# A change to a kernel

A Trainium2 kernel in raw Bass. Each change is traced through the code before it is run; then its result is given, and at the end why.

## The inputs

From the reference program:

~~~python
D_MODEL = 2048
BATCH = 1
SEQ = 256
DEPTH = 1
DEC_BATCH = 8
DEC_SEQ = 4
PAST_LEN = 256
PAGE_SIZE = 128
HEAD_DIM = 128
N_HEADS = D_MODEL // HEAD_DIM
H_A = N_HEADS // 2
H_M = N_HEADS - H_A
W_A = H_A * HEAD_DIM
W_M = H_M * HEAD_DIM
MIX_WIDTH = W_A + W_M
QK_M = 2 * W_M
N_IN = 3 * W_A + H_A + QK_M + 2 * W_M + 2 * H_M
D_FF = 128 * ((8 * D_MODEL // 3 + 127) // 128)
CONV_W = 4
MLSTM_CHUNK = 64
Q_BLOCK = 128
EPS = 1e-6
ATTN_SCALE = HEAD_DIM ** -0.5
kernel_name = 'fox_mlstm_parallel_heads_macaron_step'
~~~

The reference program's inputs, by name, type and shape:

~~~text
x_prompt: float32 [1, 256, 2048]
x_sample: float32 [8, 4, 2048]
cache_k: float32 [1, 20, 128, 8, 128]
cache_v: float32 [1, 20, 128, 8, 128]
cache_logf: float32 [1, 20, 128, 8]
state_conv: float32 [1, 8, 3, 2048]
state_C: float32 [1, 8, 8, 128, 128]
state_n: float32 [1, 8, 8, 128]
state_m: float32 [1, 8, 8]
page_table: int32 [8, 2]
g_ffn1: float32 [1, 2048]
w1_gate: float32 [1, 2048, 5504]
w1_up: float32 [1, 2048, 5504]
w1_down: float32 [1, 5504, 2048]
g_mix: float32 [1, 2048]
w_in: float32 [1, 2048, 7192]
b_fox_f: float32 [1, 8]
b_m_i: float32 [1, 8]
b_m_f: float32 [1, 8]
conv_w: float32 [1, 4, 2048]
conv_b: float32 [1, 2048]
g_q: float32 [1, 128]
g_k: float32 [1, 128]
g_out_a: float32 [1, 8, 128]
g_out_m: float32 [1, 8, 128]
w_out: float32 [1, 2048, 2048]
g_ffn2: float32 [1, 2048]
w2_gate: float32 [1, 2048, 5504]
w2_up: float32 [1, 2048, 5504]
w2_down: float32 [1, 5504, 2048]
~~~

## The kernel

This version passes the check below. Parts that the changes do not touch are left out, as marked.

~~~python
from contextlib import ExitStack
import concourse.bass as bass
from concourse import mybir
from concourse.alu_op_type import AluOpType as ALU
F32 = mybir.dt.float32
F32R = mybir.dt.float32r
I32 = mybir.dt.int32
ACT = mybir.ActivationFunctionType
AX = mybir.AxisListType
P = 128
D = 2048
KD = D // P
# ... lines 13 to 56 left out
def build(nc, A, O):
# ... lines 58 to 75 left out
    ident, ones = t_("ident", [P, P]), t_("ones", [P, P])
# ... lines 77 to 107 left out
    ps = ctx.enter_context(nc.psum_tensor("ps", [P, NBANK, 512], F32))
# ... lines 109 to 198 left out
    small_loaded, pool_const = sem("small_loaded"), sem("pool_const")
# ... lines 200 to 218 left out
    wg, wu, wd = ([tiles_of(A[f"w{n}_{kind}"]) for n in (1, 2)] for kind in ("gate", "up", "down"))
    wi, wo = tiles_of(A["w_in"]), tiles_of(A["w_out"])
    @block.sync
    def _(sp):
# ... lines 223 to 336 left out
    def _(pool):
        nc.gpsimd.memset(ones[:, :], 1.0).then_inc(pool_const, 1)
        nc.gpsimd.memset(ident[:, :], 0.0).then_inc(pool_const, 1)
        pool.wait_ge(pool_const, 2)
        nc.gpsimd.affine_select(out=upper[:, :], in_=ones[:, :], compare_op=ALU.is_ge, fill=0.0, base=0,
                                pattern=[[1, P]], channel_multiplier=-1)
        nc.gpsimd.affine_select(out=lower[:, :], in_=ones[:, :], compare_op=ALU.is_ge, fill=0.0, base=0,
                                pattern=[[-1, P]], channel_multiplier=1)
        nc.gpsimd.affine_select(out=block4[:, :].rearrange("p (b t) -> p b t", t=TS),
                                in_=ones[0:SM, 0:SM].rearrange("p (b t) -> p b t", t=TS), compare_op=ALU.is_ge,
                                fill=0.0, base=0, pattern=[[-TS, NB], [0, TS]], channel_multiplier=1)
        nc.gpsimd.affine_select(out=ident[:, :], in_=ident[:, :], compare_op=ALU.not_equal, fill=1.0, base=0,
                                pattern=[[-1, P]], channel_multiplier=1).then_inc(pool_const, 1)
        pool.wait_ge(pool_const, 3)
        nc.gpsimd.affine_select(out=block4[:, :].rearrange("p (b t) -> p b t", t=TS),
                                in_=block4[:, :].rearrange("p (b t) -> p b t", t=TS), compare_op=ALU.is_ge,
                                fill=0.0, base=TS - 1, pattern=[[TS, NB], [0, TS]],
                                channel_multiplier=-1).then_inc(pool_const, 1)
        nc.gpsimd.affine_select(out=strip[:, :], in_=ones[:, 0:4], compare_op=ALU.is_ge, fill=0.0, base=0,
                                pattern=[[-SM, 4]], channel_multiplier=1).then_inc(pool_const, 1)
        pool.wait_ge(pool_const, 5)
        nc.gpsimd.affine_select(out=strip[:, :], in_=strip[:, :], compare_op=ALU.is_ge, fill=0.0, base=SM - 1,
                                pattern=[[SM, 4]], channel_multiplier=-1).then_inc(pool_const, 1)
# ... lines 360 to 415 left out
        pool.wait_ge(sem("n_rows_ready"), 2)
# ... lines 417 to 435 left out
    def _(act):
# ... lines 437 to 449 left out
        def split_groups(g, n, after, last=False):
# ... lines 451 to 553 left out
        def natural_copy(dst, bank, i, made, name):
            t, half, n = i // 2, i % 2, TT[i // 2][1]
            act.wait_ge(sem(made), i + 1)
            nc.scalar.copy(dst[0:n, t, half * 512:half * 512 + 512], ps[0:n, bank, :]).then_inc(sem(name), 1)
# ... lines 558 to 700 left out
    def _(dve):
# ... lines 702 to 725 left out
        def head_norm(j, x, gain):
            dve.wait_ge(sem("spread_done"), j + 1)
            bank = j % 2 + (6 if j < 2 * H else 1)
            return lambda out: nc.vector.scalar_tensor_tensor(out, x, gain, ps[:, bank, 0:T], ALU.mult, ALU.mult)
# ... lines 730 to 748 left out
        def first_group(i, g):
# ... lines 750 to 766 left out
            if i == 0:
# ... lines 768 to 770 left out
                dve.wait_ge(pool_const, 6)
# ... lines 772 to 858 left out
        dve.wait_ge(pool_const, 4)
# ... lines 860 to 1180 left out
        dve.wait_ge(sem("kmsT_done"), 2)
        dve.wait_ge(sem("qw_ready"), 1)
        for i in range(2):
            ins = nc.vector.tensor_tensor(
                qn[:, :, halves[i]].rearrange("p h (b t) -> p h b t", t=TS),
                qw[:, :, i, halves[i]].rearrange("p h (b t) -> p h b t", t=TS),
                n0T[:, 32 * i:32 * (i + 1)].rearrange("p (b h) -> p h b", h=H).unsqueeze(3).to_broadcast([P, H, 4, TS]),
                ALU.mult)
        ins.then_inc(sem("qn_ready"), 1)
        dve.wait_ge(sem("ws_exp"), 1)
        dve.wait_ge(sem("ws_scores"), 1)
        nc.vector.tensor_tensor(Ws[:, :, :], Ws[:, :, :], ps[0:SM, 7, 0:256].rearrange("p (h s) -> p h s", h=H),
                                ALU.mult).then_inc(sem("ws_ready"), 1)
        for h in range(H):
            dve.wait_ge(sem("dC_done"), h + 1)
            dve.wait_ge(sem("qC_done"), h + 1)
            for b in range(NB):
                x, c = C_ring[h % 4][:, b, :], TS * b + TS - 1
                ins = nc.vector.scalar_tensor_tensor(x, x, s_all[:, h, 0, c:c + 1],
                                                     ps[:, 3 + b % 4, b // 4 * HD:(b // 4 + 1) * HD], ALU.mult, ALU.add)
            ins.then_inc(sem("C_new"), 1)
            if h >= 2:
                dve.wait_ge(sem(f"Cp_stored{h % 2}"), 16 * (h // 2))
            nc.vector.tensor_copy(Cp[:, h % 2, :], ps[:, 3, 256:256 + HD]).then_inc(sem("Cp_ready"), 1)
            nc.vector.tensor_copy(n_new[:, 0, h:h + 1], ps[:, 3, 256 + HD:257 + HD])
            nc.vector.tensor_copy(kmn[:, 0, h * HD:(h + 1) * HD], ps[:, 4, 256:256 + HD]).then_inc(sem("state_out"), 1)
            if h + 1 < H:
                weights(h + 1)
        dve.wait_ge(sem("num_sample"), 1)
        nc.vector.tensor_copy(vm[:, :, TP:T], ps[:, 5, 0:256].rearrange("p (h s) -> p h s", h=H)).then_inc(sem("h_sample"), 1)
        dve.wait_ge(sem("sum_done"), SUM_Y + H)
        nc.vector.tensor_copy(counts[0:SM, :], ps[0:SM, 7, 0:TP])
        nc.vector.tensor_copy(counts[SM:2 * SM, P:TP], ps[SM:2 * SM, 7, P:TP])
        nc.vector.tensor_copy(counts[2 * SM:3 * SM, :], ps[2 * SM:3 * SM, 7, 0:TP]).then_inc(sem("counts_ready"), 1)
        dve.wait_ge(sem("nT_done"), 1)
        nc.vector.tensor_copy(n_rows[:, 0, :], ps[0:NB * H, 0, 0:HD]).then_inc(sem("n_rows_ready"), 1)
        nc.vector.tensor_copy(n_rows[0:H, 1, :], ps[0:H, 0, HD:2 * HD]).then_inc(sem("n_rows_ready"), 1)
        dve.wait_ge(sem("counts_summed"), 1)
        dve.wait_ge(sem("sum_done"), SUM_Y + H + 1)
        pieces = ((slice(0, TP), ps[0:H, 1, 0:TP], ps[0:H, 2, 0:TP]), (slice(TP, T), ps[0:H, 6, 0:SM], ps[0:H, 6, 64:64 + SM]))
        for c, den_h, sum_h in pieces:
            ins = nc.vector.scalar_tensor_tensor(ws_row[:, c], den_h, -1.0, em_row[:, c], ALU.mult, ALU.max)
        link(ins)
        for c, den_h, sum_h in pieces:
            ins = nc.vector.tensor_tensor(ws_row[:, c], den_h, ws_row[:, c], ALU.max)
        link(ins)
        link(nc.vector.reciprocal(ws_row[:, :], ws_row[:, :]))
        link(nc.vector.tensor_tensor(r_row[:, :], ws_row[:, :], ws_row[:, :], ALU.mult))
        dve.wait_ge(sem("sum_done"), SUM_Y + 2 * H + 1)
        for c, den_h, sum_h in pieces:
            nc.vector.tensor_tensor(xt[0:H, 1, c], sum_h, r_row[:, c], ALU.mult)
        link(nc.vector.tensor_copy(xt[0:H, 0, :], ps[0:H, 3, 0:T]))
        for b in range(4):
            dve.wait_ge(sem(f"C_stored{b}"), 16 * (H // 4))
        for b in range(2):
            dve.wait_ge(sem(f"Cp_stored{b}"), 16 * (H // 2))
        link(rsqrt_mean(3, root, rs[0:H, :, :], xt[0:H, :, :], xt[0:H, :, :], HD))
        link(nc.vector.tensor_tensor(root[:, 1, :], root[:, 1, :], ws_row[:, :], ALU.mult))
        parts(root, *root_parts).then_inc(sem("root_ready"), 1)
        for j in range(KD + 1):
            if j < KD:
                if j >= 2:
                    dve.wait_ge(sem("xn_ready"), 32 + j - 1)
                src = (ya if j < H else vm)[:, j % H, :]
                gain = vecs[:, (V_GA if j < H else V_GM) + j % H:(V_GA if j < H else V_GM) + j % H + 1]
                if j == H:
                    dve.wait_ge(sem("gated"), H + 1)
                ins = head_norm(2 * H + j, src, gain)(xt[:, j % 2, :])
                ins.then_inc(sem("xn_tmp"), 1)
            if j >= 1:
                operand_lo(j - 1, y_hi, y_lo)
        first_half(groups["out"], 1.0)
        last_half(2, groups["out"], 1.0, groups["gu1c"].width)
        dve.wait_ge(out_stored, 12 * 16)
        swiglu(1)
        for i in range(12):
            if i % 2 == 1:
                dve.wait_ge(sem("y_rows_done"), i + 1)
                t, n = TT[i // 4]
                nc.vector.tensor_copy(y_rows[0:n, t, (i % 4) * 512:(i % 4 + 1) * 512], ps[0:n, i % 4, :]).then_inc(sem("y_rows_ready_v"), 1)
# ... lines 1261 to 1266 stand in the diff
                pe.wait_ge(w_lo_ready, (turn0 + kt) * SLOTS + (2 * pair + 2))
                pe.wait_ge(x_ready[0], kt * SLOTS + (x_ready[1] + slots[-1] + 1))
                for b, c in enumerate(g.tiles):
                    if first and pair == 0:
                        pe.wait_ge(banks_free, gi * NBANK + (b + 1))
                    out = ps[:, b, 0:T]
                    for s in slots:
                        hi, lo, k = w_hi[:, s, c:c + P], w_lo[:, s, c:c + P], kt * SLOTS + s
                        mm(out, hi, x_hi[:, k, :], start=first and pair == 0 and s == slots[0], stop=False)
                        mm(out, hi, x_lo[:, k, :], start=False, stop=False)
                        ins = mm(out, lo, x_hi[:, k, :], start=False, stop=last and pair == 1 and s == slots[-1])
                    if b == len(g.tiles) - 1:
                        ins.then_inc(w_used, 1)
                    elif last and pair == 1:
                        ins.then_inc(bank_done, 1 if b < len(g.tiles) - 2 else NBANK + 1 - len(g.tiles))
                    if between:
                        between(2 * kt + pair, b)
        def group_products(g, i, x_hi, x_lo, x_ready):
            turn0, gi = i * g.turns + g.turn, i + g.index
            turn_products(g, turn0, gi, 0, x_hi, x_lo, True, False, x_ready)
            with pe.Fori(1, g.turns - 1) as kt:
                turn_products(g, turn0, gi, kt, x_hi, x_lo, False, False, x_ready)
            turn_products(g, turn0, gi, g.turns - 1, x_hi, x_lo, False, True, x_ready)
        def first_group(i, g, x_hi, x_lo, x_ready):
            turn_products(g, g.turn, g.index, 0, x_hi, x_lo, True, False, x_ready)
            with pe.Fori(1, g.turns - 1) as kt:
                turn_products(g, g.turn, g.index, kt, x_hi, x_lo, False, False, x_ready)
            if i == 0:
                pe.wait_ge(small_loaded, 16 * 16)
                tr(ps[:, 6, 0:P], vec_rows[:, 0, :], ident[:, :])
                tr(ps[:, 6, P:P + 18], vec_rows[0:18, 1, :], ident[0:18, 0:18])
                mm(ps[:, 6, 160:162], spread[:, :], block4[:, 0:2 * TS:TS], start=True, stop=True)
                mm(ps[:, 6, 192:224], spread[:, :], ident[0:SM, 0:SM], start=True, stop=True).then_inc(sem("vecT_done"), 1)
            pe.wait_ge(banks_free, NBANK + g.index * NBANK)
            pe.wait_ge(sem("x_added"), (KD - 1) * (i + 1))
            mm(ps[:, 7, 0:T], ones[:, :], x_acc, start=True, stop=True).then_inc(sem("x_summed"), 1)
            turn_products(g, g.turn, g.index, g.turns - 1, x_hi, x_lo, False, True, x_ready)
        def groups_products(g, count, x_hi, x_lo, x_ready):
            if count == 1:
                group_products(g, 0, x_hi, x_lo, x_ready)
            else:
                with pe.Fori(0, count) as i:
                    group_products(g, i, x_hi, x_lo, x_ready)
        def sums(i, bank, stop_start):
            pe.wait_ge(sem("sq_ready"), i + 1)
            mm(ps[:, bank, 0:T], ones[:, :], sq_ring[i % 4], start=stop_start[0],
               stop=stop_start[1]).then_inc(sem("sum_done"), 1)
        def spread_row(out, h, parts, start=True, stop=True):
            n = parts[0].shape[0]
            mm(out, sel[0:n, h, :], parts[0], start=start, stop=False)
            return mm(out, sel[0:n, h, :], parts[1], start=False, stop=stop)
        def head_sums(i0, bank, heads):
            for j in heads:
                pe.wait_ge(sem("sq_ready"), i0 + j + 1)
                mm(ps[0:H, bank + j // H, 0:T], one_hot[:, j % H, 0:H], sq_ring[(i0 + j) % 4], start=j % H == 0,
                   stop=j % H == H - 1).then_inc(sem("sum_done"), 1)
        def head_spread(bank, used, used0, n):
            pe.wait_ge(sem("root_ready"), n + 1)
            for j in range(2 * H):
                if j >= 2:
                    pe.wait_ge(sem(used), used0 + j - 1)
                spread_row(ps[:, bank + j % 2, 0:T], j % H, [x[:, j // H, :] for x in root_parts]).then_inc(
                    sem("spread_done"), 1)
        def swiglu(n):
            x, hid = mem[n]["x"], mem[n]["hid"]
            xr, hr = (sem("xn_ready"), 48 * n), sem("hid_ready")
            first_group(2 * n, groups[f"gu{n}c"], *x, xr)
            groups_products(groups[f"gu{n}a"], 5, *x, xr)
# ... lines 1335 to 1343 stand in the diff
                pe.wait_ge(sem("xT_copied"), t - 6)
            for r, n in TT:
                ins = tr(ps[:, 1 + t % 7, r * P:r * P + n], x_rows[0:n, r, t * P:(t + 1) * P], ident[0:n, 0:n])
                if t == 0 and r == 0:
                    ins.then_inc(w_used, 2)
            ins.then_inc(sem("xT_done"), 1)
        swiglu(0)
        g = groups["in_a"]
        xr = (sem("xn_ready"), 16)
        first_group(1, g, xm_hi, xm_lo, xr)
        lf = lambda t, kind, n=P: LF[0:n, t, kind * H:(kind + 1) * H]
        def gates():
            pe.wait_ge(sem("w_gates_split"), 1)
            for k in range(KD):
                out = ps[0:3 * H, 6, 0:T]
                mm(out, w_gates_hi[:, k, :], xm_hi[:, k, :], start=k == 0, stop=False)
                mm(out, w_gates_hi[:, k, :], xm_lo[:, k, :], start=False, stop=False)
                ins = mm(out, w_gates_lo[:, k, :], xm_hi[:, k, :], start=False, stop=k == KD - 1)
            ins.then_inc(sem("gates_done"), 1)
        def gates_to_columns():
            pe.wait_ge(sem("gates_row_ready"), 1)
            for t, n in TT:
                ins = tr(ps[0:n, 7, t * 3 * H:(t + 1) * 3 * H], gates_row[:, t * P:t * P + n], ident[0:3 * H, 0:3 * H])
            ins.then_inc(sem("gates_t_done"), 1)
        def k_spread(h):
            if h == 0:
                pe.wait_ge(sem("root_ready"), 1)
            if h >= 2:
                pe.wait_ge(sem("qk_normed"), h - 1)
            spread_row(ps[:, 6 + h % 2, 0:T], h, [x[:, 1, :] for x in root_parts]).then_inc(sem("spread_done"), 1)
        def q_spread(h):
            pe.wait_ge(sem("qk_normed"), H + h - 1)
            if 4 <= h < 6:
                pe.wait_ge(sem("kn_ready"), h + 1)
            spread_row(ps[:, 6 + h % 2, 0:T], h, [x[:, 0, :] for x in root_parts]).then_inc(sem("spread_done"), 1)
        def k_natural(i):
            (t, n), half = TT[i // 2], i % 2
            if i < 2:
                pe.wait_ge(sem("qk_normed"), H + 3 + i)
            else:
                pe.wait_ge(sem("kn_ready"), i - 1)
            for j in range(4):
                ins = tr(ps[0:n, 6 + i % 2, j * P:(j + 1) * P], ka[:, 4 * half + j, t * P:t * P + n], ident[:, :])
            ins.then_inc(sem("kT_done"), 1)
        def c_sums():
            pe.wait_ge(sem("qk_normed"), 2 * H - 1)
            mm(ps[0:H, 6, 0:P], lf(0, 0), neg_upper[:, :], start=True, stop=True)
            mm(ps[0:H, 6, P:TP], lf(0, 0), neg_ones[:, :], start=True, stop=False)
            mm(ps[0:H, 6, P:TP], lf(1, 0), neg_upper[:, :], start=False, stop=True).then_inc(sem("c_done"), 1)
        def beside_g1(step, b):
            if step == 1 and b == 5:
                gates()
            if step == 2 and b == 5:
                gates_to_columns()
            if step >= 5 and b == 5:
                head_sums(SUM_QK, 6, range(2 * step - 10, 2 * step - 8))
        def beside_g2(step, b):
            if step == 0 and b == 5:
                pe.wait_ge(sem("lf_ready"), 1)
            if 2 <= step <= 4 and b == 5:
                head_sums(SUM_QK, 6, range(2 * step + 2, 2 * step + 4))
        def beside_g3(step, b):
            if step == 0 and b == 5:
                head_sums(SUM_QK, 6, range(12, 2 * H))
            if step == 3:
                k_spread(b)
            if step == 4 and b < 2:
                k_spread(6 + b)
            if step == 4 and b >= 2:
                q_spread(b - 2)
            if step == 5:
                k_natural(b)
            if step == 6 and b < 4:
                q_spread(4 + b)
            if step == 6 and b == 4:
                c_sums()
        for i, beside in ((1, beside_g1), (2, beside_g2), (3, beside_g3)):
            for kt in range(g.turns):
                turn_products(g, g.turn + i * g.turns, g.index + i, kt, xm_hi, xm_lo, kt == 0, kt == g.turns - 1, xr, beside)
        pe.wait_ge(banks_free, NBANK + G_M * NBANK)
# ... lines 1424 to 1427 left out
                    pe.wait_ge(sem(read), i + 1)
                for j in range(4):
                    ins = tr(ps[0:n, bank0 + i, j * P:(j + 1) * P], src(4 * half + j, t * P, n), ident[:, :])
                ins.then_inc(sem(made), 1)
        pe.wait_ge(sem("neg_c_ready"), 1)
        natural(lambda h, c, n: ya[:, h, c:c + n], 2, "vT_done")
        pe.wait_ge(sem("vn_ready"), 6)
        def scores(h):
            if h >= 2:
                pe.wait_ge(sem("s_masked"), h - 1)
            for q, c0, c1 in ((0, 0, P), (1, P, 384)):
                out, n = ps[:, h % 2, c0:c1], c1 - c0
                mm(out, qa[:, h, q * P:(q + 1) * P], ka[:, h, 0:n], start=True, stop=False)
                ins = spread_row(out, h, [x[:, 0:n] for x in neg_c_parts], start=False)
            ins.then_inc(sem("s_done"), 1)
        def probs_t(h):
            pe.wait_ge(sem("p_ready"), h + 1)
            if h >= 2:
                pe.wait_ge(sem("pt_ready"), h - 1)
            for c in range(3):
                ins = tr(ps[:, 2 + h % 2, c * P:(c + 1) * P], Sm[:, h % 2, c * P:(c + 1) * P], ident[:, :])
            ins.then_inc(sem("pt_done"), 1)
        def values(h):
            pe.wait_ge(sem("pt_ready"), h + 1)
            if h >= 1:
                pe.wait_ge(sem("ya_ready"), h)
            mm(ps[:, 4, 0:TP], vn[:, 0, h * HD:(h + 1) * HD], PT[:, h % 2, 0:TP], start=True, stop=True)
            mm(ps[:, 4, P:TP], vn[:, 1, h * HD:(h + 1) * HD], PT[:, h % 2, TP:384], start=False, stop=True,
               skip_group_check=True).then_inc(sem("o_done"), 1)
        def keys_t(p):
            pe.wait_ge(sem(f"page_loaded{p % 3}"), 16 * (p // 3 + 1))
            if p >= 1:
                pe.wait_ge(sem("kpT_lo"), p)
                pe.wait_ge(sem("kpT_hi"), p)
            for half in range(2):
                for i in range(4):
                    c = (4 * half + i) * HD
                    ins = tr(ps[:, 5 + 2 * half, i * P:(i + 1) * P], page[:, p % 3, c:c + HD], ident[:, :])
                ins.then_inc(sem("kpT_done"), 1)
        def page_scores(p):
            b, c = p // NPG, p % NPG
            pe.wait_ge(sem("kpT_lo"), p + 1)
            pe.wait_ge(sem("kpT_hi"), p + 1)
            pe.wait_ge(sem("qz_ready"), b + 1)
            for h in range(H):
                r, col = h % 4 * SM, h // 4 * 256 + c * P
                ins = mm(ps[r:r + SM, 6, col:col + P], qz[:, b % 2, h * SM:(h + 1) * SM],
                         kpT[:, p % 2, h * HD:(h + 1) * HD], start=p == 0 and h < 4,
                         stop=True, skip_group_check=True)
            ins.then_inc(sem("sT_done"), 1)
        scores(0)
        for h in range(H):
            keys_t(2 * h)
            if h + 1 < H:
                scores(h + 1)
            page_scores(2 * h)
            probs_t(h)
            keys_t(2 * h + 1)
            if h >= 1:
                values(h - 1)
            page_scores(2 * h + 1)
        values(H - 1)
        for h in range(H):
            r = h % 4 * SM
            ins = mm(ps[r:r + SM, 5, h // 4 * SM:(h // 4 + 1) * SM], qa[:, h, TP:T], ka[:, h, TP:T], start=h < 4,
                     stop=True, skip_group_check=True)
        ins.then_inc(sem("sT_done"), 1)
        pe.wait_ge(sem("nl_ready"), 1)
        add = dict(start=False, stop=True, skip_group_check=True)
        for g2 in range(2):
            r = slice(g2 * P, (g2 + 1) * P)
            o0, o1 = ps[:, 6, g2 * 256:g2 * 256 + P], ps[:, 6, g2 * 256 + P:(g2 + 1) * 256]
            mm(o0, nl_past[:, 0, r], upper[:, :], **add)
            mm(o1, nl_past[:, 0, r], ones[:, :], **add)
            mm(o1, nl_past[:, 1, r], upper[:, :], **add)
        for g2 in range(2):
            r = slice(g2 * P, (g2 + 1) * P)
            o2 = ps[:, 5, g2 * SM:(g2 + 1) * SM]
            mm(o2, nl_past[:, 0, r], ones[:, 0:SM], **add)
            mm(o2, nl_past[:, 1, r], ones[:, 0:SM], **add)
# ... lines 1508 to 1513 stand in the diff
            tr(ps[:, 0, 256 + g2 * P:256 + (g2 + 1) * P], Ps[:, g2, P:2 * P], ident[:, :])
            ins = tr(ps[0:SM, 1, g2 * P:(g2 + 1) * P], Ps[:, g2, 2 * P:T], ident[:, :])
        ins.then_inc(sem("sample_pT"), 1)
        pe.wait_ge(sem("sample_pT_ready"), 2)
        for h in range(H):
            r = h % 4 * SM
            mm(ps[r:r + SM, 2, h // 4 * HD:(h // 4 + 1) * HD], PTn[:, h * SM:(h + 1) * SM],
               vn[0:SM, 2, h * HD:(h + 1) * HD], start=h < 4, stop=True, skip_group_check=True)
        for p in range(NB * NPG):
            pe.wait_ge(sem(f"v_loaded{p % VRING}"), 16 * (p // VRING + 1))
            pe.wait_ge(sem("pz_ready"), p + 1)
            for h in range(H):
                r = h % 4 * SM
                ins = mm(ps[r:r + SM, 2, h // 4 * HD:(h // 4 + 1) * HD], pz[:, p % 4, h * SM:(h + 1) * SM],
                         v_page[p % VRING][:, h * HD:(h + 1) * HD], **add)
            ins.then_inc(sem("sample_pv"), 1)
        pe.wait_ge(sem("out_rows_ready"), 1)
        for g2 in range(2):
            ins = tr(ps[:, 1, g2 * P:(g2 + 1) * P], out_rows[:, g2 * HD:(g2 + 1) * HD], ident[:, :])
        ins.then_inc(sem("sample_oT"), 1)
        gi_ = lambda t, n=P: G[0:n, t, 2 * H:3 * H]
        for bank, up, one, up4 in ((3, neg_upper, neg_ones, neg_upper4), (4, upper, ones, upper4)):
            for t in range(2):
                o = ps[0:H, bank, t * P:(t + 1) * P]
                if bank == 3:
                    mm(o, gi_(t), ident[:, :], start=True, stop=False)
                if t == 1:
                    mm(o, lf(0, 1), one[:, :], start=bank == 4, stop=False)
                mm(o, lf(t, 1), up[:, :], start=bank == 4 and t == 0, stop=True)
            o = ps[0:H, bank, TP:T]
            if bank == 3:
                mm(o, gi_(2, SM), ident[0:SM, 0:SM], start=True, stop=False)
            mm(o, lf(2, 1, SM), up4[:, :], start=bank == 4, stop=True).then_inc(sem("rows_done"), 1)
        pe.wait_ge(sem("state_loaded"), 3 * 16)
        tr(ps[:, 0, 0:NB * H], n_rows[:, 0, :], ident[0:NB * H, 0:NB * H]).then_inc(sem("edges_done"), 1)
# ... lines 1549 to 1554 stand in the diff
        pe.wait_ge(banks_free, NBANK + G_O * NBANK)
        pe.wait_ge(sem("s_rows_ready"), 1)
        for b in range(2):
            for j in range(4):
                ins = mm(ps[:, 6 + b, j * 96:(j + 1) * 96], sel[0:H, 4 * b + j, :].bitcast(F32), s_rows[:, :, :], start=True, stop=True)
            ins.then_inc(sem("s_all_done"), 1)
        natural(lambda h, c, n: vm[:, h, c:c + n], 0, "vT_done")
        pe.wait_ge(sem("rows_exp"), 3)
        pe.wait_ge(sem("s_all_ready"), 1)
        for a, row in enumerate((r_row, ws_row)):
            for t, n in TT:
                ins = tr(ps[0:n, 6, (3 * a + t) * H:(3 * a + t + 1) * H], row[:, t * P:t * P + n], ident[0:H, 0:H])
        ins.then_inc(sem("nat_done"), 1)
        def by_sequence(src, bank, made):
            for h in range(4):
                for j in range(4):
                    ins = mm(ps[j * SM:j * SM + 8, bank, h * HD:(h + 1) * HD], src(h)[:, j * 8:(j + 1) * 8], ident[:, :],
                             start=True, stop=True)
            ins.then_inc(sem(made), 1)
        pe.wait_ge(sem("s_all_ready"), 2)
        pe.wait_ge(sem("vws_ready"), 1)
        by_sequence(lambda h: vws[:, h, :], 7, "vsT_done")
        pe.wait_ge(sem("km_ready"), H)
        for i in range(4):
            pe.wait_ge(sem("vn_ready"), 6 + i + 1)
            for j in range(4):
                ins = tr(ps[:, i, j * P:(j + 1) * P], ext[:, H + 4 * (i % 2) + j, i // 2 * P:(i // 2 + 1) * P], ident[:, :])
            ins.then_inc(sem("kT_done"), 1)
        pe.wait_ge(sem("kws_ready"), 1)
        for i in range(2):
            pe.wait_ge(sem("vmn_sample"), i + 1)
            by_sequence(lambda h: kws[:, 4 * i + h, :], 4 + i, "kmsT_done")
        pe.wait_ge(sem("nat_ready"), 1)
        by_sequence(lambda h: vws[:, 4 + h, :], 6, "vsT_done")
        def scores(h):
            if h >= 1:
                pe.wait_ge(sem("w_ready"), h)
            else:
                pe.wait_ge(sem("kw_ready"), 2)
            k_, q_ = ext[:, H + h, :], ext[:, h, :]
            mm(ps[:, 0, 0:TP], k_[:, 0:P], q_[:, 0:TP], start=True, stop=True)
            mm(ps[:, 0, TP:384], k_[:, P:TP], q_[:, P:TP], start=True, stop=True)
            if h >= 1:
                pe.wait_ge(sem("e_exp"), 2 * h)
            spread_row(ps[:, 1, 0:TP], h, [x[:, 0:TP] for x in nR_parts], stop=False)
            mm(ps[:, 1, 0:P], ident_r[:, :], tri_r[:, :], start=False, stop=True)
            spread_row(ps[:, 1, TP:384], h, [x[:, P:TP] for x in nR_parts], stop=False)
            mm(ps[:, 1, TP:384], ident_r[:, :], tri_r[:, :], start=False, stop=True).then_inc(sem("sm_done"), 1)
        scores(0)
        for j in range(2 * H):
            if j == 0:
                pe.wait_ge(sem("kw_ready"), 4)
            if j == 2 * H - 8:
                pe.wait_ge(sem("kms_ready"), 2)
            ins = tr(ps[0:27, 2 + j // 4, (j % 4) * P:(j % 4 + 1) * P], conv_last[:, j, :], ident[:, :])
            if j % 4 == 3:
                ins.then_inc(sem("conv_rows_done"), 1)
        pe.wait_ge(sem("v_seq_ready"), 1)
        for h in range(H):
            ins = mm(ps[0:SM, 7, h * SM:(h + 1) * SM], ext[:, H + h, TP:T], ext[:, h, TP:T], start=True, stop=True)
        ins.then_inc(sem("ws_scores"), 1)
        pe.wait_ge(sem("conv_rows_ready"), 4)
        pe.wait_ge(sem("v_seq_ready"), 2)
        pe.wait_ge(sem("qw_ready"), 1)
        add = dict(start=False, skip_group_check=True)
        def head_sum(h):
            pe.wait_ge(sem("sq_ready"), SUM_Y + h + 1)
            mm(ps[2 * SM:3 * SM, 7, 0:TP], one_hot[:, h, :], sq_ring[(SUM_Y + h) % 4][:, 0:TP], start=h == 0, stop=True,
               skip_group_check=True).then_inc(sem("sum_done"), 1)
        for h in range(H):
            hd = slice(h * HD, (h + 1) * HD)
            if h >= 1:
                pe.wait_ge(sem("state_out"), h)
            mm(ps[:, 3, 256:257 + HD], kmn[:, 0, hd], vmn[:, 0, h, :], start=True, stop=False)
            mm(ps[:, 3, 256:257 + HD], kmn[:, 1, hd], vmn[:, 1, h, :], start=False, stop=True)
            for j in range(4):
                r = slice(j * SM, j * SM + 8)
                ins = mm(ps[:, 3 + j, 0:TP], kms[r, hd], v_seq[r, h, :, :], start=True, stop=True)
            ins.then_inc(sem("dC_done"), 1)
            pe.wait_ge(sem(f"C_loaded{h % 4}"), 16 * (h // 4 + 1))
            for b in range(NB):
                r = slice(b % 4 * SM, (b % 4 + 1) * SM)
                ins = mm(ps[r, 4, 256:256 + HD], qw[:, h, b // 4, :], C_ring[h % 4][:, b, :], start=b < 4, stop=True,
                         skip_group_check=True)
            ins.then_inc(sem("qC_done"), 1)
            if h + 1 < H:
                scores(h + 1)
            pe.wait_ge(sem("w_ready"), h + 1)
            if h >= 1:
                pe.wait_ge(sem("sq_ready"), SUM_Y + h)
            else:
                pe.wait_ge(sem("ws_ready"), 1)
            W = Wt[:, h % 2, :]
            mm(ps[:, 2, 0:TP], vmn[:, 0, h, 0:HD], W[:, 0:TP], start=True, stop=True)
            mm(ps[:, 2, P:TP], vmn[:, 1, h, 0:HD], W[:, TP:384], stop=True, **add).then_inc(sem("num_done"), 1)
            for c, cols, w in ((0, slice(0, TP), W[:, 0:TP]), (1, slice(P, TP), W[:, TP:384])):
                mm(ps[c * SM:(c + 1) * SM, 7, cols], one_hot[:, h, :], w, start=h == 0, stop=True, skip_group_check=True)
# ... lines 1652 to 1657 stand in the diff
        for h in range(H):
            ins = mm(ps[:, 5, h * SM:(h + 1) * SM], kmn[:, 0, h * HD:(h + 1) * HD], seq_rows[:, :], stop=True, **add)
        ins.then_inc(sem("num_sample"), 1)
        pe.wait_ge(sem("qn_ready"), 1)
        for h in range(H):
            mm(ps[0:SM, 6, 0:SM], one_hot[:, h, :], qn[:, h, :], start=h == 0, stop=True, skip_group_check=True)
        for h in range(H):
            mm(ps[0:SM, 6, 0:SM], one_hot[0:SM, h, :], Ws[:, h, :], stop=True, **add)
        pe.wait_ge(sem("counts_ready"), 1)
        mm(ps[0:H, 1, 0:TP], head_rows[0:2 * SM, :], counts[0:2 * SM, :], start=True, stop=True)
        mm(ps[0:H, 2, 0:TP], ident[2 * SM:3 * SM, 2 * SM:2 * SM + H], counts[2 * SM:3 * SM, :], start=True,
           stop=True).then_inc(sem("counts_summed"), 1)
        tr(ps[0:NB * H, 0, 0:HD], n_new[:, 1:1 + NB, :].rearrange("p b h -> p (b h)"), ident[:, :])
        tr(ps[0:H, 0, HD:2 * HD], n_new[:, 0, :], ident[:, :]).then_inc(sem("nT_done"), 1)
        pe.wait_ge(sem("sample_sq"), 1)
        for h in range(H):
            ins = mm(ps[0:SM, 6, 64:64 + SM], one_hot[:, h, :], sq_ring[0][:, h * SM:(h + 1) * SM], stop=True, **add)
        ins.then_inc(sem("sum_done"), 1)
        for j in range(H):
# ... lines 1677 to 1682 stand in the diff
        groups_products(groups["out"], 2, y_hi, y_lo, (sem("xn_ready"), 32))
        swiglu(1)
        pe.wait_ge(banks_free, NBANK + n_groups * NBANK)
        for i in range(12):
            t, n = TT[i // 4]
            if i >= 4:
                pe.wait_ge(sem("y_rows_ready" if i % 2 == 0 else "y_rows_ready_v"), (i - 4) // 2 + 1)
            for j in range(4):
                ins = tr(ps[0:n, i % 4, j * P:(j + 1) * P], X[:, (i % 4) * 4 + j, t * P:t * P + n], ident[:, :])
            ins.then_inc(sem("y_rows_done"), 1)
    ctx.close()
_OUTS = [("y_prompt", (1, TP, D)), ("y_sample", (NB, TS, D)), ("k_prompt", (1, 1, TP, H, HD)),
         ("v_prompt", (1, 1, TP, H, HD)), ("logf_prompt", (1, 1, TP, H)), ("conv_prompt", (1, 1, CW - 1, QK)),
         ("C_prompt", (1, 1, H, HD, HD)), ("n_prompt", (1, 1, H, HD)), ("m_prompt", (1, 1, H)),
         ("k_sample", (1, NB, TS, H, HD)), ("v_sample", (1, NB, TS, H, HD)), ("logf_sample", (1, NB, TS, H)),
         ("conv_sample", (1, NB, CW - 1, QK)), ("C_sample", (1, NB, H, HD, HD)), ("n_sample", (1, NB, H, HD)),
         ("m_sample", (1, NB, H))]
def kernel(**inputs):
    import numpy as _np
    import concourse.bacc as _bacc
    from concourse.bass_utils import run_bass_kernel_spmd as _run
    nc = _bacc.Bacc("TRN2", target_bir_lowering=False, num_devices=1)
    arrays, A, O = {}, {}, {}
    for name, value in inputs.items():
        a = _np.ascontiguousarray(value)
        arrays[f"in_{name}"] = a
        A[name] = nc.dram_tensor(f"in_{name}", a.shape, mybir.dt.from_np(a.dtype), kind="ExternalInput").ap()
    for name, shape in _OUTS:
        O[name] = nc.dram_tensor(f"out_{name}", shape, F32, kind="ExternalOutput").ap()
    build(nc, A, O)
    r = _run(nc, [arrays], core_ids=[0])
    return tuple(r.results[0][f"out_{name}"] for name, _ in _OUTS)
~~~

## The check

Each version is built for the chip and then run in the instruction-level simulator with its race detector on. The run must end, and the outputs must be finite and agree with the reference within bounds. A version can fail by a data race, a semaphore race, a deadlock, NaN or inf, wrong values, a read of memory that it has not written, or a refusal by the build. The simulator fills memory that was never written with NaN and refuses most reads of bytes that still belong to an earlier tile. The race detector takes semaphore waits and drains, with what follows from them, as order. Queue order serves between TensorE's matmuls and transposes, except in the row-tile case below; on another engine it does not order a compute instruction's write after an earlier compute instruction's read, whatever the distance. It also counts as data races, when nothing orders them, two engines on one PSUM bank and 32-partition quadrant, reads included; two matmuls from different row tiles of one tiling mode into one bank and quadrant; and two Pool instructions in which different Q7 cores both read or both write the same 16 partitions, the cores being counted from each operand's start partition. A wait on an engine's compute instruction covers its earlier compute instructions. Most reads of SBUF or PSUM bytes last written under another tensor's name are refused, padding included.

## Change 1, to the kernel above

~~~diff
--- before.py
+++ after.py
@@ -1261,6 +1261,9 @@
     @block.tensor
     def _(pe):
         mm, tr = nc.tensor.matmul, nc.tensor.transpose
+        def keep_busy(bank, n):
+            for _ in range(n):
+                mm(ps[:, bank, 0:P], ones[:, :], ones[:, :], start=True, stop=True)
         def turn_products(g, turn0, gi, kt, x_hi, x_lo, first, last, x_ready, between=None):
             for pair in range(2):
                 slots = [s for s in (2 * pair, 2 * pair + 1) if not (last and 0 < g.real % SLOTS <= s)]
@@ -1335,9 +1338,12 @@
             groups_products(groups[f"down{n}a"], 2, *hid, (hr, 43 * n))
             groups_products(groups[f"gu{n}b"], 5, *x, xr)
             groups_products(groups[f"down{n}b"], 2, *hid, (hr, 43 * n + CHUNK))
+        pe.wait_ge(pool_const, 1)
+        keep_busy(7, 7)
         pe.wait_ge(pool_const, 4)
         pe.wait_ge(sem("g1_loaded"), 16)
         tr(ps[:, 0, 0:KD], g1_rows[:, :], ident[0:KD, 0:KD]).then_inc(sem("g1T_done"), 1)
+        keep_busy(7, 18)
         for t in range(KD):
             pe.wait_ge(sem(f"x_loaded{t // 8}"), 48)
             if t >= 7:
@@ -1508,6 +1514,7 @@
             mm(o2, nl_new[:, r], upper4[:, :], **add)
             ins = mm(o2, spread[:, :], mask4_q[:, :], **add)
         ins.then_inc(sem("sample_logits"), 1)
+        keep_busy(3, 12)
         for g2 in range(2):
             pe.wait_ge(sem("sample_p"), g2 + 1)
             tr(ps[:, 0, g2 * P:(g2 + 1) * P], Ps[:, g2, 0:P], ident[:, :])
@@ -1549,6 +1556,7 @@
         for j in range(2 * H):
             ins = tr(ps[:, 5, j * 24:(j + 1) * 24], conv_rows[0:24, j * P:(j + 1) * P], ident[0:24, 0:24])
         ins.then_inc(sem("edges_done"), 1)
+        keep_busy(2, 12)
         pe.wait_ge(sem("ext_edges"), 2)
         pe.wait_ge(sem("ya_ready"), H + 1)
         groups_products(groups["in_m"], 4, xm_hi, xm_lo, (sem("xn_ready"), 16))
@@ -1652,6 +1660,7 @@
             if h >= 1:
                 head_sum(h - 1)
         head_sum(H - 1)
+        keep_busy(2, 4)
         pe.wait_ge(sem("state_out"), H)
         for h in range(H):
             mm(ps[:, 5, h * SM:(h + 1) * SM], vmn[0:SM, 2, h, 0:HD], Ws[:, h, :], start=h == 0, stop=True, skip_group_check=True)
@@ -1677,6 +1686,7 @@
             i = SUM_Y + H + 1 + j
             pe.wait_ge(sem("sq_ready"), i)
             mm(ps[0:H, 3, 0:T], one_hot[:, j, 0:H], sq_ring[i % 4], start=j == 0, stop=j == H - 1).then_inc(sem("sum_done"), 1)
+        keep_busy(0, 30)
         head_spread(1, "xn_tmp", 0, 1)
         pe.wait_ge(sem("xn_tmp"), KD)
         pe.wait_ge(sem("n_rows_ready"), 2)
~~~

### Trace

1. The hunks, in order.
- `keep_busy(bank, n)`: n matmuls `ones` × `ones` into `ps[:, bank, 0:P]`, all four quadrants, `start=True`, no wait, no increment.
- `pe.wait_ge(pool_const, 1)`, then 7 writes to bank 7.
- 18 more writes to bank 7 after the `g1T_done` transpose.
- 12 writes to bank 3 after `sample_logits`.
- 12 writes to bank 2 after the second `edges_done`.
- 4 writes to bank 2 after `head_sum(H - 1)`.
- 30 writes to bank 0 before `head_spread(1, "xn_tmp", 0, 1)`.

2. Operand legality. `mm(ps[:, 7, 0:T], ones[:, :], x_acc, ...)` uses `ones` as stationary and `mm(o1, nl_past[:, 0, r], ones[:, :], **add)` uses it as moving. It is [128, 128] SBUF, and the output is 128 fp32 columns inside one bank. Both operands are legal, and no memory is added.

3. The new wait `pool_const >= 1`. Pool increments in this order: memset `ones` (1), memset `ident` (2), then selects up to 6. Can the `ident` memset meet value 1 first? The Trainium skill, "GPSIMD Engine Reference", says each core starts instruction N+1 only after its share of N, and completion needs all eight cores. The `ones` memset therefore completes first, and value 1 covers the write of `ones`. Pool's later reads of `ones` meet only reads.

4. Bank 7 at the start. No engine has touched it at that point in the printed code. The first real write is `ps[:, 1 + t % 7, ...]` at t = 6, later on the TensorE queue with the same full tile; it overwrites columns 0:128. The copy-out lines are left out; t = 6's transposes carry `xT_done` = 7, which follows all 25 dummies.

5. Bank 3 after `sample_logits`. The last use is `probs_t(7)`, bank `2 + 7 % 2` = 3. `values(7)` waits `pt_ready >= 8` before these dummies, which covers that copy. The next writes are the bank 3 row sums with `start=True`, on TensorE.

6. Bank 2 after `edges_done`. Bank 2 held the sample PV sum. `pe.wait_ge(sem("out_rows_ready"), 1)` stands earlier, and the single wait covers both `g2` halves of `out_rows`. The producer of `out_rows` is left out. On the printed lines the read precedes the dummies.

7. Bank 2 after `head_sum(7)`. Trip h writes `ps[:, 2, 0:TP]` and increments `num_done`. It guards the overwrite with `sq_ready >= SUM_Y + h`. Trip 1 waits SUM_Y + 1, trip 4 waits SUM_Y + 4, trip 7 waits SUM_Y + 7. `head_sum(7)` waits `SUM_Y + h + 1` = SUM_Y + 8, which is the guard a trip 8 would use. The dummies sit behind the same guard as the loop's own overwrites. The later `mm(ps[0:H, 2, 0:TP], ...)` uses `start=True` and follows on the queue.

8. Bank 0 at the end: what does it hold? TensorE wrote `tr(ps[0:NB * H, 0, 0:HD], ...)` and `tr(ps[0:H, 0, HD:2 * HD], ...)`, then `nT_done`. VectorE waits `nT_done >= 1` and copies `ps[0:64, 0, 0:128]` and `ps[0:8, 0, 128:256]` into `n_rows`, raising `n_rows_ready` to 1 and 2. The dummies overwrite `ps[0:128, 0, 0:128]`, the same bytes as the first copy and the same bank and quadrant as the second.

9. Does any wait put those copies before the dummies? `pe.wait_ge(sem("n_rows_ready"), 2)` comes after `keep_busy(0, 30)`, as does `root_ready >= 2` in `head_spread`. The waits between `nT_done` and the dummies are `sample_sq >= 1` and `sq_ready >= i`. For j = 0, i = SUM_Y + 9; for j = 7, i = SUM_Y + 16.

10. Who raises those? The printed VectorE stream after the `n_rows` copies increments `root_ready`, `xn_tmp` and others, but contains no `sq_ready` or `sample_sq` increment. The producer lines are left out. `sample_sq` would follow `h_sample`, which VectorE raises before the `n_rows` copies. After the copies VectorE waits `sum_done >= SUM_Y + 2 * H + 1`: 8 head sums, 1 sample sum, 8 loop sums = 17. Its next printed increment visible to TensorE, `root_ready`, therefore follows the last loop matmul, so `sq_ready` up to SUM_Y + 16 cannot depend on it. The `link` chain semaphores are not printed as waited on by TensorE.

11. In the other direction, VectorE's copies wait only for `nT_done`, which is earlier than the dummies; the dummies carry no increment. No printed wait orders the two accesses either way. The Trainium skill, "PSUM — Partial Sum Buffer", counts a TensorE write and a VectorE read on one bank and quadrant as a collision.

12. Weighing. Steps 2 to 7 close on printed waits or TensorE queue order. The bank 0 dummies are unordered against the `n_rows` copies on every schedule, so the detector should report them during the run. Corrupted `n_sample` values are only a possible consequence and would show later. The forecast is a data race on PSUM bank 0.

Verdict before the run: it fails with a data race (chance of passing: 10 in 100).

### Result

The version failed with a data race.

~~~text
PsumBankConflict: PSUM bank conflict (core 0): PE WRITE(ps) and the earlier DVE READ(ps) both use PSUM bank 0, partitions 0-31, and nothing orders them: the earlier instruction is DVE instruction #1221 and engine PE is only synchronized with DVE instructions through #1219.
Prior Instruction I-5860 : DVE TensorCopy out=[dt.float32@n_rows_set+128:[[256, 8], [1, 128]]] in=[dt.float32@ps_set+128:[[4096, 8], [1, 128]]]  update:S[n_rows_ready]++1
Current Instruction I-11871 :  PE Matmult out=[dt.float32@ps_set:[[4096, 128], [1, 128]]] in=[dt.float32@ones_set:[[128, 128], [1, 128]], dt.float32@ones_set:[[128, 128], [1, 128]]] start_tensor_calc=True stop_tensor_calc=True tile_size=(128, 128) tile_position=(0, 0) 
~~~

## Trying a fix

Steps 8 to 12 found this: the `keep_busy(0, 30)` write meets `n_rows_ready` copy #1221, while TensorE is synchronized only through #1219, likely the last `counts` copy. A repair needs `n_rows_ready >= 2` before the dummies; waiting there keeps them ahead of `head_spread`.

~~~diff
--- before.py
+++ after.py
@@ -1687,4 +1687,5 @@
             pe.wait_ge(sem("sq_ready"), i)
             mm(ps[0:H, 3, 0:T], one_hot[:, j, 0:H], sq_ring[i % 4], start=j == 0, stop=j == H - 1).then_inc(sem("sum_done"), 1)
+        pe.wait_ge(sem("n_rows_ready"), 2)
         keep_busy(0, 30)
         head_spread(1, "xn_tmp", 0, 1)
~~~

Count 2 covers both `n_rows` copies. VectorE needs only `counts_ready` work and `nT_done` to reach them, both already behind TensorE, so no deadlock arises. Quadrants 2 and 3 of bank 0 last held `scores(7)`, covered by `w_ready >= 8`. The later equal wait is harmless. The other dummies ran before the reported one without a message. The remaining risk is an omitted reader of bank 0, which seems small. Chance of passing: 94 in 100.

The patched version passed the check.

The run confirms that waiting for `n_rows_ready >= 2` ahead of `keep_busy(0, 30)` cures the race without a deadlock; it was not run on a chip. The dummies no longer overlap the two `n_rows` copies. Placing them after the existing wait would also order them, but behind `head_spread`. The forecast's cover by `w_ready >= 8` rests on left-out VectorE or ScalarE lines. No run tested the other hunks alone.

## Why change 1 failed

The rule comes from the message and from the Trainium skill, "PSUM — Partial Sum Buffer": two engines on one bank and quadrant need an order, even at different addresses. Before the change, `pe.wait_ge(sem("n_rows_ready"), 2)` stood ahead of the next TensorE writes to bank 0.

A chip is exposed too (not run): by that page an overlap raises `PSUM_COLLISION`, status 1004, with wrong reads, and dummies that land first would overwrite the bytes of the first copy.

The trace in hindsight. Steps 8 to 11 decided it, step 9 above all, and they hold.

Step 10 inferred from the order of the printed waits that the left-out producers of `sample_sq` and `sq_ready` do not follow the `n_rows` copies; the message bears that out. Steps 4, 5 and 6 rested on left-out readers of banks 7, 3 and 2. The patched version keeps those calls and passes, so the checker finds them ordered.

To carry over. When dummy matmuls are inserted into a PSUM bank, find the VectorE and ScalarE reads and writes of that bank and quadrant, at any columns. Those that come before must be covered by a TensorE wait ahead of the inserted matmuls, and those that come after must wait for an increment on the last of them or on a later TensorE matmul, transpose or drain. The matmuls must also not overwrite values that are still to be read.
